# A change to a kernel

A Trainium2 kernel in raw Bass. Each change is traced through the code before it is run; then its result is given, and at the end why.

## The inputs

From the reference program:

~~~python
D_MODEL = 1024
BATCH = 1
SEQ = 128
DEPTH = 2
DEC_BATCH = 1
DEC_SEQ = 256
PAST_LEN = 128
GRID_W = 64
HEAD_DIM = 64
DIFF_HEADS = 4
GQA_HEADS = 8
GQA_KV_HEADS = 2
GQA_GROUP = GQA_HEADS // GQA_KV_HEADS
DIFF_WIDTH = DIFF_HEADS * 2 * HEAD_DIM
GQA_WIDTH = GQA_HEADS * HEAD_DIM
KV_WIDTH = GQA_KV_HEADS * HEAD_DIM
MIX_WIDTH = DIFF_WIDTH + GQA_WIDTH
IN_COLS = 3 * DIFF_WIDTH + GQA_WIDTH + 2 * KV_WIDTH
IN_SPLITS = (DIFF_WIDTH, 2 * DIFF_WIDTH, 3 * DIFF_WIDTH,
             3 * DIFF_WIDTH + GQA_WIDTH, 3 * DIFF_WIDTH + GQA_WIDTH + KV_WIDTH)
D_FF = 2816
N_EXPERTS = 8
TOP_K = 2
N_DENSE = (DEPTH + 1) // 2
N_MOE = DEPTH // 2
Q_BLOCK = 128
ROPE_THETA = 10000.0
EPS = 1e-6
DEEPNORM_ALPHA = (2 * DEPTH) ** 0.25
DEEPNORM_BETA = (8 * DEPTH) ** -0.25
kernel_name = "hybrid_diffusion_diffattn_gqa_moe_step"
~~~

The reference program's inputs, by name, type and shape:

~~~text
x_prompt: float32 [1, 128, 1024]
x_sample: float32 [1, 256, 1024]
cache_a_k: float32 [1, 2, 128, 4, 2, 64]
cache_a_v: float32 [1, 2, 128, 4, 128]
cache_b_k: float32 [1, 2, 128, 2, 64]
cache_b_v: float32 [1, 2, 128, 2, 64]
c: float32 [1, 1024]
c_ctx: float32 [1024]
w_ada: float32 [2, 1024, 6144]
b_ada: float32 [2, 6144]
w_in: float32 [2, 1024, 2304]
w_out: float32 [2, 1024, 1024]
diff_lambda: float32 [2, 4, 64]
diff_subln: float32 [2, 128]
qk_norm_gain: float32 [2, 2, 64]
ln_gain: float32 [2, 2, 1024]
ln_bias: float32 [2, 2, 1024]
w_ffn_gate: float32 [1, 1024, 2816]
w_ffn_up: float32 [1, 1024, 2816]
w_ffn_down: float32 [1, 2816, 1024]
w_router: float32 [1, 1024, 8]
w_moe_gate: float32 [1, 8, 1024, 2816]
w_moe_up: float32 [1, 8, 1024, 2816]
w_moe_down: float32 [1, 8, 2816, 1024]
~~~

## The kernel

This version passes the check below. Parts that the changes do not touch are left out, as marked.

~~~python
import math
from contextlib import ExitStack
import numpy as np
import concourse.bass as bass
from concourse import mybir
F32 = mybir.dt.float32
F32R = mybir.dt.float32r
I32 = mybir.dt.int32
ALU = mybir.AluOpType
ACT = mybir.ActivationFunctionType
AX = mybir.AxisListType.X
P = 128
D = 1024
KD = D // P
DEPTH = 2
NT = 3
HD = 64
DH, GH, GKV = 4, 8, 2
# ... lines 19 to 24 left out
FC = 256
NCH = F // FC
NE = 8
GRID_W = 64
EPS = 1e-6
ALPHA = (2 * DEPTH) ** 0.25
# ... lines 31 to 33 left out
GU_SLOTS = 3
D_SLOTS = 3
# ... lines 36 to 42 left out
C_ID, C_UP, C_ONES = 0, 128, 256
C_COS, C_SIN = 384, 512
C_SEL = 640
C_PIECE = 896
C_LOW = 920
# ... lines 48 to 53 left out
C_ORDER = C_LEVEL + 11
C_END = C_ORDER + 3 * 8
SLOTS_PADDED = 1152
FS = 512
NSUPER = 6
RING = 11
GRANULES = 33
# ... lines 61 to 65 left out
STEPS = 33
HELD = 4
TABLE = 10
T_KIND, T_BASE, T_REST, T_PART, T_ROW, T_EVEN, T_ODD = [TABLE * k for k in range(7)]
# ... lines 70 to 75 stand in the diff
    return [(GRANULES * turn + 6 * sc, sc, (turn + sc) % 2 if sc < NSUPER - 1 else turn)
            for turn in range(2) for sc in range(NSUPER)]
def blocks_of(groups, tail, partner):
    out = [(0, P * g, 2 * g, 0) for g in range(groups)]
    if tail:
        out.append((tail, P * groups, 2 * groups, 0))
    if partner:
        out.append((partner, WIDEST, 2 * groups + (tail > 0), 1))
    return out
def steps_of(blocks, paired):
    out = []
    for n, (at, sc, role) in enumerate(supers_of(paired)):
        mine = [b for b, block in enumerate(blocks) if block[3] == role]
        full = [b for b in mine if blocks[b][0] == 0]
# ... lines 90 to 97 stand in the diff
def gu_granule(at, sc, kc):
    return (at + kc // 2, kc % 2) if sc < NSUPER - 1 else (at + kc // 4, kc % 4)
def d_granule(at, sc, f):
    return at + (4 + f // 2 if sc < NSUPER - 1 else 2), f % 2
def granule_of(pos):
    sc, q = divmod(pos, 6)
    kind = "gu" if q < (4 if sc < NSUPER - 1 else 2) else "d"
# ... lines 105 to 110 left out
def step_shape(sc, kind):
    last = sc == NSUPER - 1
    if kind == 0:
        return P, FC
    if kind == 2:
        return P, P if last else FC
    return 64 if last else P, P
SINGLES = [(0, 1, 0), (0, 2, 0), (1, 0, 0), (1, 1, 0), (1, 2, 0), (2, 0, 0), (2, 1, 0), (2, 2, 0), (3, 0, 0)]
VARIANTS = SINGLES + [(groups, tail, partner) for groups in (1, 2) for tail in range(3) for partner in (1, 2)]
def shape_constants():
# ... lines 121 to 131 left out
    pos = np.arange(2 * P)
# ... lines 133 to 158 left out
def build(nc, x_prompt, x_sample, cache_a_k, cache_a_v, cache_b_k, cache_b_v, c, c_ctx, w_ada,
# ... lines 160 to 163 left out
    with ctx:
        def sb(name, shape, dt=F32):
            return ctx.enter_context(nc.sbuf_tensor(name, shape, dt))
        def sb_two(name, shape):
            with nc.sbuf_tensor(name, shape, F32) as values:
                pass
            return values, sb(name + "_parts", shape, F32R)
        def sem(name):
# ... lines 172 to 178 stand in the diff
        qkv = qkv_flat[:, 0:NT * COLS].rearrange("p (i d) -> p i d", i=NT)
        scratch, scratch_parts = sb_two("scratch", [P, KD * SLOTS_PADDED])
        cache_a = sb("cache_a", [P, 2, DW])
        small = sb("small", [P, 1152])
# ... lines 183 to 194 stand in the diff
        lam_exp = sb("lam_exp", [P, 2])
        neg_lam = sb("neg_lam", [P, 1])
        subln = small[:, 896:1024]
        qk_gain = small[:, 1024:1152].rearrange("p (a d) -> p a d", a=2)
# ... lines 199 to 207 left out
        mv = sb("mv", [P, 2])
        mv_end = sb("mv_end", [P, NT, 2])
        shift = sb("shift", [P, NT])
        w_rt = sb("w_rt", [P, KD, NE])
# ... lines 212 to 218 stand in the diff
        gates = sb("gates", [P, NT, NE])
        gsum = sb("gsum", [P, NT])
        slot_of = sb("slot_of", [P, NT, NE])
        where = sb("where", [P, NT, 2])
# ... lines 223 to 232 left out
        row_gate = sb("row_gate", [P, 2, NT])
        row_at = sb("row_at", [P, 2, NT], I32)
        wanted = sb("wanted", [P, 2, NE])
        ahead_of = sb("ahead_of", [P, 2, NE])
        counted = sb("counted", [P, 4])
        alone = sb("alone", [P, 2, NE])
# ... lines 239 to 245 stand in the diff
        proj_w_hi = d_ring_parts
        out_w_hi = scratch_parts[:, 0:2048]
        proj_in_hi = scratch_parts[:, 5632:8704].rearrange("p (k t) -> p k t", k=KD)
        pT = scratch[:, 7168:8704].rearrange("p (s c k) -> p s c k", s=2, c=2)
        hT_all = scratch[:, :].rearrange("p (k t) -> p k t", k=KD)
        hid_e = cst[:, C_IOTA:C_IOTA + 512].rearrange("p (s f) -> p s f", s=2)
        hidT_e = cst[:, C_COS:C_COS + 512].rearrange("p (s f) -> p s f", s=2)
# ... lines 253 to 256 left out
        hidT_lo = scratch_parts[:, 8064:8576].rearrange("p (s f t) -> p s f t", s=2, f=2)
        o_flat = o[:, :, :].rearrange("p i d -> p (i d)")
        ffn_in_hi = o_parts[:, :, :].rearrange("p i d -> p (i d)").rearrange("p (k t) -> p k t", k=KD)
# ... lines 260 to 266 stand in the diff
        pick_first = hT[:, :, :].rearrange("p k t -> p (k t)")[:, 0:NT * HALF_SLOTS].rearrange("p (i t) -> p i t", i=NT)
        mixed_end = hT[:, :, :].rearrange("p k t -> p (k t)")[:, 0:D]
        turned = small[:, 0:4 * NE * NE].rearrange("p (n a e) -> p n a e", n=4, a=NE)
        compared = small[:, 4 * NE * NE:6 * NE * NE].rearrange("p (n a e) -> p n a e", n=2, a=NE)
        in_turn = small[:, 6 * NE * NE:7 * NE * NE].rearrange("p (a e) -> p a e", a=NE)
        before = small[:, 7 * NE * NE:8 * NE * NE].rearrange("p (a e) -> p a e", a=NE)
        rope_a = o_flat[:, 0:512]
        rope_b = o_flat[:, 512:1024]
# ... lines 275 to 280 stand in the diff
        late_rows = y_sb
        y_rows = nc.dram_tensor("y_rows", (ROWS_MAX + 4 * P, D), F32, kind="Internal").ap()
        ps = ctx.enter_context(nc.psum_tensor("ps", [P, 8, 512], F32))
        ident = cst[:, C_ID:C_ID + P]
# ... lines 285 to 289 left out
        gu_landed = [sem(f"gu_landed{k}") for k in range(GU_SLOTS)]
        d_landed = [sem(f"d_landed{k}") for k in range(D_SLOTS)]
# ... lines 292 to 323 left out
        gu_mm = sem("gu_mm")
# ... lines 325 to 327 left out
        hidT_copied = sem("hidT_copied")
        hidT_rest = sem("hidT_rest")
# ... lines 330 to 350 left out
        gather_mm = sem("gather_mm")
        gather_act = sem("gather_act")
        gather_dve = sem("gather_dve")
        slots_cleared = sem("slots_cleared")
        ring_landed = [sem(f"ring_landed{k}") for k in range(RING)]
        gu_freed = sem("gu_freed")
        d_freed = sem("d_freed")
        hTg_act = sem("hTg_act")
        hTg_dve = sem("hTg_dve")
        hTg_rest_act = sem("hTg_rest_act")
        hTg_rest_dve = sem("hTg_rest_dve")
        y_mm = sem("y_mm")
# ... lines 363 to 368 stand in the diff
        early_landed = [sem(f"early_landed{i}") for i in range(NT)]
        late_landed = [sem(f"late_landed{i}") for i in range(NT)]
        shift_ready = sem("shift_ready")
# ... lines 372 to 379 left out
        DENSE = NT * NCH
# ... lines 381 to 396 left out
        gu_value, used = [], [0] * GU_SLOTS
# ... lines 398 to 433 left out
        def expert_loop(eng, at_top, run):
            on = [eng.engine]
            name = f"experts_{eng.engine.name}"
            count = nc.alloc_registers(f"{name}_t", engines=on)
            nc.regs_mov(count, 0)
            nc.br(f"{name}_top", engines=on)
            ahead = []
            last = len(VARIANTS) - 1
# ... lines 442 to 472 left out
        def _(sp):
# ... lines 474 to 509 left out
            def freed(t, pos):
                kind, _, _, k = granule_of(pos)
# ... lines 512 to 539 left out
            for i in range(NT):
                sp.wait_ge(out_ready[i], 1)
                dst = y_prompt[0] if i == 0 else y_sample[0][P * (i - 1):P * i, :]
# ... lines 543 to 545 left out
        def _(pool):
# ... lines 547 to 565 left out
            def load_ln(l, which):
                dst = ln_rows(2 * l + which)
                pool.dma_start(dst[0], ln_gain[l, which].partition_broadcast(P)).then_inc(ln_loaded, 16)
                pool.dma_start(dst[1], ln_bias[l, which].partition_broadcast(P)).then_inc(ln_loaded, 16)
            pool.memset(cond[:, :, :], 0.0).then_inc(pads_cleared, 1)
            pool.memset(bada[:, :], 0.0).then_inc(pads_cleared, 1)
# ... lines 572 to 574 left out
            pool.dma_start(bada[0:12, :], b_ada[0].rearrange("(j n) -> j n", n=512)).then_inc(bada_loaded, 16)
            pool.dma_start(cst[:, :], consts).then_inc(first_loaded, 16)
# ... lines 577 to 579 left out
            for l in range(DEPTH):
# ... lines 581 to 601 left out
                if l == 0:
                    pool.wait_ge(ada_mm, 12)
                    pool.dma_start(bada[0:12, :], b_ada[1].rearrange("(j n) -> j n", n=512)).then_inc(bada_loaded, 16)
# ... lines 605 to 607 left out
                else:
                    pool.wait_ge(gather_mm, 16)
                if l == 0:
                    rstds(3, 1)
# ... lines 612 to 623 stand in the diff
                pool.tensor_tensor(rstd[:, i:i + 1], var_in[:, i:i + 1], neg_half[:, i:i + 1],
                                   ALU.pow).then_inc(rstd_ready, 1)
                if i == 0:
                    pool.wait_ge(ln_loaded, 128)
# ... lines 628 to 633 left out
        def _(act):
            def copy_ada_row(l, j):
                a = 12 * l + j
                act.wait_ge(ada_mm, a + 1)
                if j >= 10:
                    dst = gate2_rows[:, j - 10, :]
                    if l:
                        act.wait_ge(ada_expanded, 16)
                else:
                    dst = ada_row[:, :]
                    if a:
                        act.wait_ge(ada_expanded, 16 * l + ada_expands_before(j))
                act.activation(dst, ps[:, piece_bank(l, j), :], ACT.Copy).then_inc(ada_row_copied, 1)
            def split_proj_weight(l, h):
                k, value, _, hi = proj_half(l, h)
# ... lines 649 to 658 left out
                act.activation(hi, value, ACT.Copy).then_inc(weight_hi, 1)
            def split_ffn_weight(q):
                ch, part = divmod(q, 3)
                value, _, hi = ffn_part(q)
                if part < 2:
                    k = dense_gu + ch
                    act.wait_ge(gu_landed[gu_slot[k]], gu_value[k])
                    if ch >= 2:
                        act.wait_ge(gu_mm, NT * (ch - 1))
# ... lines 668 to 709 left out
            def copy_qkv(l, place):
                n = ORDER[place]
                c0, w = PIECE_COLS[n]
                for i in range(NT):
                    q = 15 * l + 3 * place + i
                    act.wait_ge(qkv_mm, q + 1)
                    dst, src = qkv[:, i, c0:c0 + w], ps[:, (3 * place + i) % 4, 0:w]
                    if n == 3:
                        dst = dst.rearrange("p (h g d) -> p g h d", g=GKV, d=HD)
                        src = src.rearrange("p (g h d) -> p g h d", g=GKV, d=HD)
                    act.activation(dst, src, ACT.Copy).then_inc(qkv_copied, 1)
            def copy_qt(l, gs):
                for g in gs:
# ... lines 723 to 725 left out
                    dst = {0: qT[:, 0:4, t0:t0 + P], 1: kT[:, 0:4, t0:t0 + P], 3: qT[:, 4:8, t0:t0 + P],
# ... lines 727 to 838 left out
            for n, k in enumerate(HALF_ORDER):
                act.wait_ge(hTok_mm, n + 1)
                act.activation(h_hi[:, k // 2, 512 * (k % 2):512 * (k % 2) + 512], ps[:, 1 + k, :],
                               ACT.Copy).then_inc(hTok_hi, 1)
# ... lines 843 to 845 left out
            def columns(base, rest, part):
                act.activation(hT[:, 0:4, 0:P], hT_all[:, 0:4, bass.ds(base, P)], ACT.Copy).then_inc(hTg_act, 1)
                act.activation(hT[:, 0:4, P:WIDEST], hT_all[:, 0:4, bass.ds(rest, WIDEST - P)], ACT.Copy)
                act.activation(hT[:, 0:4, WIDEST:TOKENS], hT_all[:, 0:4, bass.ds(part, TOKENS - WIDEST)],
                               ACT.Copy).then_inc(hTg_rest_act, 1)
            for m in range(0, 16, 2):
                if m == 8:
                    act.wait_ge(pick_ready, 2)
                    act.wait_ge(gather_act, 4)
                    act.wait_ge(gather_dve, 4)
                    columns(0, P, WIDEST)
                act.wait_ge(gather_mm, m + 1)
                act.activation(hT_all[:, m % KD, HALF_SLOTS * (m // KD):HALF_SLOTS * (m // KD) + HALF_SLOTS], ps[:, GATHER_BANKS[m % 4], 0:HALF_SLOTS],
                               ACT.Copy).then_inc(gather_act, 1)
            act.wait_ge(gather_act, 8)
            act.wait_ge(gather_dve, 8)
            act.wait_ge(slots_cleared, 1)
            act.wait_ge(rows_cleared, 16 * -(-ROWS_MAX // P))
            act.wait_ge(sched_ready, 1).then_inc(rows_out, STORES)
            act.wait_ge(sched_ready, 1).then_inc(y_act, HELD)
            def expert(t, ng, tail, partner):
                turns = 2 if partner else 1
                s0 = t * STEPS + DENSE
                blocks = blocks_of(ng, tail, partner)
                steps = steps_of(blocks, partner > 0)
                _, ends = ends_of(steps, blocks)
                def counted_to(k):
                    return 1 if k < len(steps) - 1 else 1 + turns * STEPS - len(steps)
                def silu_step(k):
                    _, _, sc, b, _ = steps[k]
                    rows, f = step_shape(sc, blocks[b][0])
                    act.wait_ge(gu_mm, s0 + (k + 1))
                    act.activation(hid_e[0:rows, k % 2, 0:f], ps[0:rows, 6 + k % 2, 0:f], ACT.Silu).then_inc(
                        sil_ready, counted_to(k))
# ... lines 880 to 888 stand in the diff
                                  for at, w in ((T_BASE, P), (T_REST, WIDEST - P), (T_PART, TOKENS - WIDEST))]
                        if partner:
                            act.wait_ge(gu_mm, s0 + turns * STEPS).then_inc(hTg_act, 1)
                            act.wait_ge(gu_mm, s0 + turns * STEPS).then_inc(hTg_rest_act, 1)
# ... lines 893 to 899 stand in the diff
                y0 = t * HELD + HELD * (turns - 1)
                act.wait_ge(rows_out, t * STORES + STORES)
                for n, k in enumerate(sorted(ends)):
                    b = ends[k]
                    kind, _, bank, _ = blocks[b]
                    count = 1 if n < len(blocks) - 1 else turns * HELD - len(blocks) + 1
                    act.wait_ge(y_mm, y0 + (n + 1))
# ... lines 907 to 912 left out
                    ins.then_inc(y_act, count)
                act.wait_ge(y_act, t * HELD + HELD * (turns + 1))
                act.wait_ge(y_dve, t * HELD + HELD * (turns + 1))
                left = STORES * turns
                for b, (kind, _, _, role) in enumerate(blocks):
                    tall = {0: P, 1: 32, 2: 64}[kind]
                    row = rows[role] + (0 if role else P * b)
                    act.dma_start(y_rows[bass.ds(row, tall), :], y_sb[0:tall, b, :]).then_inc(rows_out, 16)
                    left -= 16
                if left:
# ... lines 923 to 928 stand in the diff
            for i in range(NT):
                act.wait_ge(shift_ready, i + 1)
                act.activation(x[:, i, :], x[:, i, :], ACT.Identity, bias=shift[:, i:i + 1],
                               scale=rstd[:, i:i + 1]).then_inc(normed, 1)
        @block.vector
        def _(dve):
# ... lines 935 to 945 left out
            def copy_expansion(l, k):
                dve.wait_ge(ada_expanded, 16 * l + k + 1)
                if k < 4 or 8 <= k < 12:
                    j = k if k < 4 else k - 2
                    s = j // 2 if j < 4 else j // 2 - 1
                    dst = mod[:, s, 4 * (j % 2):4 * (j % 2) + 4, :]
# ... lines 952 to 958 left out
            def weight_rest(value, lo, hi):
                n_weight[0] += 1
                dve.wait_ge(weight_hi, n_weight[0])
                dve.tensor_tensor(lo, value, hi.bitcast(F32), ALU.subtract).then_inc(weight_lo, 1)
            def input_rest(dst, value, hi):
                n_input[0] += 1
                dve.wait_ge(input_hi, n_input[0])
                dve.tensor_tensor(dst, value, hi.bitcast(F32), ALU.subtract).then_inc(input_lo, 1)
# ... lines 967 to 1402 left out
            dve.tensor_reduce(row_gate[:, 0, :], gates[:, :, :], AX, ALU.add)
            link(dve.tensor_scalar(row_f[:, :, :], row_f[:, :, :], -1.0, None, ALU.add))
            dve.tensor_copy(row_at[:, :, :], row_f[:, :, :]).then_inc(rows_placed, 1)
            dve.wait_ge(slots_cleared, 1)
            dve.wait_ge(gather_dve, 8)
            dve.wait_ge(gather_act, 8)
            dve.wait_ge(sched_ready, 1).then_inc(y_dve, HELD)
# ... lines 1410 to 1419 stand in the diff
                s0 = t * STEPS + DENSE
# ... lines 1421 to 1430 stand in the diff
                        if partner:
                            dve.wait_ge(gu_mm, s0 + k).then_inc(hTg_dve, 1)
                            dve.wait_ge(gu_mm, s0 + k).then_inc(hTg_rest_dve, 1)
                    dve.wait_ge(sil_ready, s0 + (k + 1))
# ... lines 1435 to 1444 stand in the diff
                for n, k in enumerate(sorted(ends)):
                    b = ends[k]
                    kind, _, bank, _ = blocks[b]
                    count = 1 if n < len(blocks) - 1 else turns * HELD - len(blocks) + 1
                    dve.wait_ge(y_mm, y0 + (n + 1))
                    if kind == 0:
                        ins = dve.tensor_copy(y_sb[:, b, 512:1024], ps[:, bank + 1, :])
# ... lines 1452 to 1457 left out
                    ins.then_inc(y_dve, count)
            def first_product(t, variant):
                with dve.If(variant > 1):
                    dve.wait_ge(sil_ready, t * STEPS + (DENSE + 1))
                    dve.tensor_tensor(hid_e[:, 0, 0:FC], hid_e[:, 0, 0:FC], ps[:, 6, FC:2 * FC], ALU.mult).then_inc(hid_ready, 1)
            expert_loop(dve, first_product, expert)
            def last_rows(i):
                dve.wait_ge(late_landed[i], 16)
# ... lines 1466 to 1485 left out
            dve.wait_ge(folded, 2 * NT)
# ... lines 1487 to 1498 left out
        def _(pe):
# ... lines 1500 to 1518 left out
            def ada_expand(l, k):
# ... lines 1520 to 1525 left out
                else:
                    half, cd = k % 4 // 2, k % 2
# ... lines 1528 to 1690 left out
            for l in range(DEPTH):
# ... lines 1692 to 1735 left out
                for i in range(NT):
                    t = slice(P * i, P * i + P)
                    for n in range(2):
                        for kc in range(KD):
                            _, _, lo, hi = proj_half(l, 10 + 2 * n + kc // 4)
# ... lines 1741 to 1817 left out
            for hf in range(2):
                pe.wait_ge(pick_ready, hf + 1)
                for kc in range(KD):
                    m = KD * hf + kc
                    if m >= 4:
                        pe.wait_ge(gather_dve if m % 2 else gather_act, (m - 4) // 2 + 1)
# ... lines 1824 to 1830 left out
                    ins.then_inc(gather_mm, 1)
            pe.wait_ge(sched_ready, 1)
            def expert(t, ng, tail, partner):
                turns = 2 if partner else 1
                s0 = t * STEPS + DENSE
                blocks = blocks_of(ng, tail, partner)
# ... lines 1837 to 1842 stand in the diff
                        pe.wait_ge(ring_landed[pos % RING], t * (32 * (GRANULES // RING)) + 32 * (pos // RING + 1))
                def ends_super(k):
                    return k + 1 == len(steps) or steps[k + 1][0] > steps[k][0]
                def ends_granule(k, q):
                    users = [m for m, (n, _, _, b, h) in enumerate(steps)
                             if n == steps[k][0] and (blocks[b][0] or h == q)]
                    return k == users[-1]
                def counted_to(k):
                    return 1 if k < len(steps) - 1 else 1 + turns * STEPS - len(steps)
                def gate_up_of(k, half):
                    _, at, sc, b, h = steps[k]
                    kind, col, _, _ = blocks[b]
                    w = FS if sc < NSUPER - 1 else FC
                    nk = 2 if sc < NSUPER - 1 else 4
                    last_user = ends_super(k)
                    frees_first = k == 1 and half == 0 and ends_super(0)
                    bank = 6 + k % 2
                    for kc in range(4 * half, 4 * half + 4):
                        pos, r = gu_granule(at, sc, kc)
                        landed(pos)
                        wt = ring[pos % RING].rearrange("p (k a f) -> p k a f", k=nk, a=2)[:, r, :, :]
                        st, sp_ = kc == 0, kc == KD - 1
                        first = None
# ... lines 1866 to 1868 left out
                        elif kind == 2:
                            f = w // 2
                            for j in range(2):
# ... lines 1872 to 1874 left out
                                first = first or ins
                        else:
                            for j in range(w // P):
# ... lines 1878 to 1880 left out
                                first = first or ins
                        if frees_first and kc == 0:
                            first.then_inc(gu_freed, 1)
                        if last_user and r == nk - 1 and not sp_:
                            ins.then_inc(gu_freed, 1)
                    if half:
                        ins.then_inc(gu_mm, counted_to(k))
                def turn_of(k):
                    _, _, sc, b, _ = steps[k]
                    _, f = step_shape(sc, blocks[b][0])
                    pe.wait_ge(hid_ready, s0 + (k + 1))
                    for q in range(f // P):
                        ins = pe.transpose(ps[:, 6 + k % 2, P * q:P * q + P], hid_e[:, k % 2, P * q:P * q + P], ident)
                    ins.then_inc(hidT_mm, counted_to(k))
                def down_of(k):
                    n_super, at, sc, b, h = steps[k]
                    kind, _, bank, _ = blocks[b]
                    w = FS if sc < NSUPER - 1 else FC
                    pe.wait_ge(hidT_copied, s0 + (k + 1))
                    frees = k + 1 < len(steps) and ends_super(k + 1)
                    fs = range(2 * h, 2 * h + 2) if kind == 0 else range(w // P)
                    for f in fs:
                        pos, r = d_granule(at, sc, f)
                        landed(pos)
                        wt = ring[pos % RING][:, D * r:D * r + D]
                        st, sp_ = k in starts and f == fs[0], k in ends and f == fs[-1]
                        if kind == 0:
                            for n in range(2):
                                ins = pe.matmul(ps[:, bank + n, :], hidT_e[:, k % 2, P * (f - fs[0]):P * (f - fs[0]) + P],
                                                wt[:, 512 * n:512 * n + 512], start=st, stop=sp_)
                                if frees and f == fs[0] and n == 0:
                                    ins.then_inc(gu_freed, 1)
                        elif kind == 2:
                            c = P * (f % 2) + 64 * (f // 2) if w == FS else 64 * f
                            for n in range(2):
                                ins = pe.matmul(ps[64 * n:64 * n + 64, bank, :], hidT_e[:, k % 2, c:c + 64],
                                                wt[:, 512 * n:512 * n + 512], start=st, stop=sp_)
                                if frees and f == fs[0] and n == 0:
                                    ins.then_inc(gu_freed, 1)
                        else:
                            for n in range(4):
                                ins = pe.matmul(ps[32 * n:32 * n + 32, bank, 0:256], hidT_e[:, k % 2, 32 * f:32 * f + 32],
                                                wt[:, 256 * n:256 * n + 256], start=st, stop=sp_)
                                if frees and f == fs[0] and n == 0:
                                    ins.then_inc(gu_freed, 1)
                        if r == 1 and sc < NSUPER - 1 and ends_granule(k, f // 2):
# ... lines 1927 to 1951 stand in the diff
                            pe.wait_ge(gather_act, 8)
# ... lines 1953 to 1959 stand in the diff
                    pe.wait_ge(hTg_dve, t + 1)
                    for kc in range(KD):
                        pos, r = gu_granule(0, 0, kc)
                        if r == 0:
                            pe.wait_ge(ring_landed[pos], t * (32 * (GRANULES // RING)) + 32)
                        wt = ring[pos].rearrange("p (k a f) -> p k a f", k=2, a=2)[:, r, :, :]
                        ins = pe.matmul(ps[:, 6, :].rearrange("p (a f) -> p a f", a=2), hT[:, kc, 0:P], wt[:, :, 0:FC],
                                        start=(kc == 0), stop=(kc == KD - 1))
                    ins.then_inc(gu_mm, 1)
# ... lines 1969 to 1976 left out
def kernel(**inputs):
# ... lines 1978 to 1984 left out
    for name, a in arrays.items():
        args.append(nc.dram_tensor(name, a.shape, mybir.dt.from_np(a.dtype), kind="ExternalInput").ap())
    for i, shape in enumerate(_OUTS):
        args.append(nc.dram_tensor(f"out_{i}", shape, F32, kind="ExternalOutput").ap())
# ... lines 1989 to 1991 left out
~~~

## The check

Each version is built for the chip and then run in the instruction-level simulator with its race detector on. The run must end, and the outputs must be finite and agree with the reference within bounds. A version can fail by a data race, a semaphore race, a deadlock, NaN or inf, wrong values, a read of memory that it has not written, or a refusal by the build. The simulator fills memory that was never written with NaN and refuses most reads of bytes that still belong to an earlier tile.

## Change 1, to the kernel above

~~~diff
--- before.py
+++ after.py
@@ -70,6 +70,10 @@
 ROWS_MAX = 1248
 STORES = 48
 WIDEST = 320
+HI_SLOTS = 7
+SUBS = 66
+RAWS = 7
+RESTS = 22
 def supers_of(paired):
     if not paired:
         return [(6 * sc, sc, 0) for sc in range(NSUPER)]
@@ -90,8 +94,45 @@
         small = [b for b in mine if blocks[b][0]]
         halves = [[(n, at, sc, b, h) for b in full] for h in range(2 if sc < NSUPER - 1 else 1)]
         small = [(n, at, sc, b, 0) for b in small]
-        out += halves[0][:1] + small + halves[0][1:] + [q for half in halves[1:] for q in half]
+        first = halves[0][:1] if n == 0 else []
+        out += first + small + halves[0][len(first):] + [q for half in halves[1:] for q in half]
     return out
+def is_split(ng):
+    return ng in (1, 2)
+def subs_of(steps, blocks):
+    out, place = [], {}
+    last = {step[0:1] + step[4:5]: k for k, step in enumerate(steps) if blocks[step[3]][0] == 0}
+    for k in range(1, len(steps) + 1):
+        new = []
+        for kind, m, count in (("gu", k, 4), ("d", k - 1, 2)):
+            if 0 < m < len(steps):
+                n, at, sc, b, h = steps[m]
+                if blocks[b][0] == 0 and (kind, n, h) not in place:
+                    new.append(((last[n, h] + (kind == "d"), kind == "d"), kind, count, n, at, sc, h))
+        for _, kind, count, n, at, sc, h in sorted(new):
+            place[kind, n, h] = len(out)
+            out += [(kind, k, n, at, sc, h, j) for j in range(count)]
+    return out, place
+def raw_steps(steps, blocks):
+    gate_up, down, count = {0: 0}, {}, 0
+    for k, (n, _, _, b, _) in enumerate(steps):
+        if blocks[b][3] == 0 and (blocks[b][0] or (k == 0 and sum(1 for q in blocks if q[0] == 0) > 1)):
+            gate_up[n] = k
+            down[n] = count
+            count += 1
+    return gate_up, down, count
+def split_steps(steps, blocks):
+    return [k for k, step in enumerate(steps) if k and blocks[step[3]][0] == 0]
+def sub_view(buffers, sub):
+    kind, _, _, at, sc, h, j = sub
+    if kind == "d":
+        pos, r = d_granule(at, sc, 2 * h + j)
+        return pos, buffers[pos % RING][:, D * r:D * r + D].rearrange("p (q f) -> p q f", q=4)
+    if sc < NSUPER - 1:
+        pos = at + j
+        return pos, buffers[pos % RING].rearrange("p (q f) -> p q f", q=4)[:, :, FC * h:FC * h + FC]
+    pos = at + j // 2
+    return pos, buffers[pos % RING][:, D * (j % 2):D * (j % 2) + D].rearrange("p (q f) -> p q f", q=4)
 def ends_of(steps, blocks):
     users = [[k for k, step in enumerate(steps) if step[3] == b] for b in range(len(blocks))]
     return {u[0]: b for b, u in enumerate(users)}, {u[-1]: b for b, u in enumerate(users)}
@@ -172,7 +213,7 @@
             return ctx.enter_context(nc.semaphore(name))
         gu_ring, gu_ring_parts = sb_two("gu_ring", [P, GU_SLOTS, KD * 512])
         d_ring, d_ring_parts = sb_two("d_ring", [P, D_SLOTS, 2 * D])
-        cst = sb("cst", [P, C_END])
+        cst, cst_parts = sb_two("cst", [P, C_END])
         x = sb("x", [P, NT, D])
         hT, hT_parts = sb_two("hT", [P, KD, TOKENS])
         qkv_flat, qkv_flat_parts = sb_two("qkv", [P, 8192])
@@ -183,12 +224,12 @@
         cache_b = small[:, 0:2 * KVW].rearrange("p (a d) -> p a d", a=2)
         o, o_parts = sb_two("o", [P, NT, D])
         gate = sb("gate", [P, 2, D])
-        ada_row = sb("ada_row", [P, 512])
+        ada_rows_two, ada_rows_parts = sb_two("ada_rows_two", [P, 1024])
+        ada_row, bada = ada_rows_two[:, 0:512], ada_rows_two[:, 512:1024]
         gate2_rows = sb("gate2_rows", [P, 2, 512])
         mod = sb("mod", [P, 4, KD, 2])
         cond_raw = sb("cond_raw", [P, 2, KD])
         cond = small[:, 256:512].rearrange("p (k c) -> p k c", k=KD)
-        bada = sb("bada", [P, 512])
         lam_in = small[:, 512:768].rearrange("p (a d) -> p a d", a=4)
         lam_tmp = small[:, 768:896].rearrange("p (a d) -> p a d", a=2)
         lam_sum = sb("lam_sum", [P, 2])
@@ -212,7 +253,7 @@
         logit = sb("logit", [P, NT, NE])
         top = sb("top", [P, NT])
         expo = sb("expo", [P, NT, NE])
-        pairs = sb("pairs", [P, 2, NT * NE * NE])
+        pairs, pairs_parts = sb_two("pairs", [P, 2, NT * NE * NE])
         pair, pair2 = pairs[:, 0, :], pairs[:, 1, :]
         place = sb("place", [P, NT, NE])
         chosen = sb("chosen", [P, NT, NE])
@@ -239,7 +280,7 @@
         leads = sb("leads", [P, NE])
         table_f = sb("table_f", [P, 7, TABLE])
         sched = sb("sched", [P, 7 * TABLE], I32)
-        squares = sb("squares", [P, 768])
+        squares, squares_parts = sb_two("squares", [P, 1024])
         qT = scratch[:, 0:3072].rearrange("p (h t) -> p h t", h=8)
         kT = scratch[:, 3072:5632].rearrange("p (h t) -> p h t", h=5)
         prob = scratch[:, 5632:7168].rearrange("p (s c k) -> p s c k", s=2, c=2)
@@ -260,7 +301,10 @@
         ln_par = o_flat[:, 0:2 * D].rearrange("p (a d) -> p a d", a=2)
         mixed = o_flat[:, 2 * D:3 * D]
         pick = o_parts[:, :, :].rearrange("p i d -> p (i d)")[:, 0:NT * SLOTS].rearrange("p (i t) -> p i t", i=NT)
-        early_rows = o
+        early_rows = small[:, 0:D]
+        hT_hi = o_parts[:, :, :].rearrange("p i d -> p (i d)")[:, 0:2 * D].rearrange("p (k t) -> p k t", k=KD)
+        hidT_hi_e = cst_parts[:, C_COS:C_COS + 512].rearrange("p (s f) -> p s f", s=2)
+        hidT_lo_e = [cst_parts[:, C_UP:C_UP + 256], pairs_parts[:, :, :].rearrange("p a q -> p (a q)")[:, 0:256]]
         ln_par_first = [qkv_flat[:, 6144:7168], cache_a[:, :, :].rearrange("p a d -> p (a d)")]
         ln_par_dense = [qkv_flat[:, 6144:7168], gate2_rows[:, :, :].rearrange("p a d -> p (a d)")]
         ln_par_end = [cache_a[:, :, :].rearrange("p a d -> p (a d)"), gate2_rows[:, :, :].rearrange("p a d -> p (a d)")]
@@ -275,6 +319,11 @@
         ffn_w_hi = [qkv_flat_parts[:, 0:6144], scratch_parts[:, 0:6144]]
         ring = ([gu_ring[:, k // 2, 2048 * (k % 2):2048 * (k % 2) + 2048] for k in range(2 * GU_SLOTS)]
                 + [d_ring[:, k, :] for k in range(D_SLOTS)] + [qkv_flat[:, 0:2048], qkv_flat[:, 2048:4096]])
+        ring_parts = ([gu_ring_parts[:, k // 2, 2048 * (k % 2):2048 * (k % 2) + 2048] for k in range(2 * GU_SLOTS)]
+                      + [d_ring_parts[:, k, :] for k in range(D_SLOTS)]
+                      + [qkv_flat_parts[:, 0:2048], qkv_flat_parts[:, 2048:4096]])
+        hi_slots = ([o_parts[:, 2, :], ada_rows_parts[:, :], squares_parts[:, :]]
+                    + [qkv_flat_parts[:, 4096 + D * j:4096 + D * j + D] for j in range(4)])
         h_hi = qkv_flat_parts[:, 0:NT * D].rearrange("p (i d) -> p i d", i=NT)
         h_lo = qkv_flat_parts[:, 4096:4096 + NT * D].rearrange("p (i d) -> p i d", i=NT)
         y_sb = qkv_flat[:, 4096:4096 + HELD * D].rearrange("p (b d) -> p b d", b=HELD)
@@ -363,6 +412,12 @@
         y_act = sem("y_act")
         y_dve = sem("y_dve")
         folded = sem("folded")
+        hT_hi_ready = sem("hT_hi_ready")
+        hT_lo_ready = sem("hT_lo_ready")
+        sub_hi = sem("sub_hi")
+        sub_lo = sem("sub_lo")
+        sub_used = sem("sub_used")
+        raw_down = sem("raw_down")
         rows_out = sem("rows_out")
         rows_cleared = sem("rows_cleared")
         rows_placed = sem("rows_placed")
@@ -612,12 +667,18 @@
                 else:
                     load_ln(1, 1)
             pool.wait_ge(rows_placed, 1)
-            for when, dst, landed in ((0, early_rows, early_landed), (1, late_rows, late_landed)):
-                pool.wait_ge(rows_out, STORES * (NE + when))
-                for i in range(NT):
-                    pool.indirect_dma_start(dst[:, i, :], None, y_rows[0:ROWS_MAX, :],
-                                            bass.IndirectOffsetOnAxis(ap=row_at[:, when, i:i + 1], axis=0)
-                                            ).then_inc(landed[i], 16)
+            pool.wait_ge(rows_out, STORES * NE)
+            for i in range(NT):
+                if i:
+                    pool.wait_ge(folded, 2 * i)
+                pool.indirect_dma_start(early_rows, None, y_rows[0:ROWS_MAX, :],
+                                        bass.IndirectOffsetOnAxis(ap=row_at[:, 0, i:i + 1], axis=0)
+                                        ).then_inc(early_landed[i], 16)
+            pool.wait_ge(rows_out, STORES * (NE + 1))
+            for i in range(NT):
+                pool.indirect_dma_start(late_rows[:, i, :], None, y_rows[0:ROWS_MAX, :],
+                                        bass.IndirectOffsetOnAxis(ap=row_at[:, 1, i:i + 1], axis=0)
+                                        ).then_inc(late_landed[i], 16)
             for i in range(NT):
                 n_rstd[0] += 1
                 pool.wait_ge(var_ready, n_rstd[0])
@@ -880,9 +941,32 @@
                 def copy_turned(k):
                     _, _, sc, b, _ = steps[k]
                     _, n = step_shape(sc, blocks[b][0])
+                    dst = hidT_hi_e if k in in_parts else hidT_e
                     act.wait_ge(hidT_mm, s0 + (k + 1))
-                    act.activation(hidT_e[:, k % 2, 0:n], ps[:, 6 + k % 2, 0:n], ACT.Copy).then_inc(
+                    act.activation(dst[:, k % 2, 0:n], ps[:, 6 + k % 2, 0:n], ACT.Copy).then_inc(
                         hidT_copied, counted_to(k))
+                in_parts = split_steps(steps, blocks) if is_split(ng) else []
+                subs = subs_of(steps, blocks)[0] if is_split(ng) else []
+                seen = set()
+                def split_high(i):
+                    pos, raw = sub_view(ring, subs[i])
+                    if pos not in seen:
+                        seen.add(pos)
+                        act.wait_ge(ring_landed[pos % RING], t * (32 * (GRANULES // RING)) + 32 * (pos // RING + 1))
+                    if i == 0:
+                        act.wait_ge(rows_out, t * STORES + STORES)
+                    if i >= HI_SLOTS:
+                        act.wait_ge(sub_used, t * SUBS + (i - HI_SLOTS + 1))
+                    act.activation(hi_slots[i % HI_SLOTS].rearrange("p (q f) -> p q f", q=4), raw, ACT.Copy).then_inc(
+                        sub_hi, 1 if i < len(subs) - 1 else 1 + turns * SUBS - len(subs))
+                def subs_before(k):
+                    return [i for i, sub in enumerate(subs) if sub[1] == k]
+                if not subs:
+                    act.wait_ge(gather_mm, 16).then_inc(sub_hi, turns * SUBS)
+                if turns > (ng > 0):
+                    act.wait_ge(gather_mm, 16).then_inc(hT_hi_ready, turns - (ng > 0))
+                for i in subs_before(1):
+                    split_high(i)
                 for k in range(1 if ng else 0, len(steps) + 1):
                     if k == len(steps):
                         places = [act.value_load(sched[0:1, bass.ds(t + (at + turns), 1)], min_val=0, max_val=SLOTS_PADDED - w)
@@ -893,7 +977,13 @@
                     if k:
                         copy_turned(k - 1)
                     if k < len(steps):
+                        ahead = subs_before(k + 1)
+                        early = ahead[:2] if len(ahead) > 2 else []
+                        for i in early:
+                            split_high(i)
                         silu_step(k)
+                        for i in ahead[len(early):]:
+                            split_high(i)
                 columns(*places)
                 rows = [act.value_load(sched[0:1, bass.ds(t + (T_ROW + role), 1)], min_val=0, max_val=ROWS_MAX)
                         for role in range(turns)]
@@ -923,6 +1013,10 @@
                     act.wait_ge(y_act, t * HELD + HELD * (turns + 1)).then_inc(rows_out, left)
             def first_silu(t, variant):
                 with act.If(variant > 1):
+                    act.wait_ge(hTg_rest_act, t + 1)
+                    act.wait_ge(hTg_dve, t + 1)
+                    act.wait_ge(hTg_rest_dve, t + 1)
+                    act.activation(hT_hi, hT[:, :, 0:2 * P], ACT.Copy).then_inc(hT_hi_ready, 1)
                     act.wait_ge(gu_mm, t * STEPS + (DENSE + 1))
                     act.activation(hid_e[:, 0, 0:FC], ps[:, 6, 0:FC], ACT.Silu).then_inc(sil_ready, 1)
             expert_loop(act, first_silu, expert)
@@ -1410,10 +1504,10 @@
             dve.wait_ge(rows_placed, 1)
             def fold(i):
                 dve.wait_ge(early_landed[i], 16)
-                dve.scalar_tensor_tensor(out=early_rows[:, i, :], in0=early_rows[:, i, :], scalar=row_gate[:, 0, i:i + 1],
+                dve.scalar_tensor_tensor(out=early_rows, in0=early_rows, scalar=row_gate[:, 0, i:i + 1],
                                          in1=gate[:, min(i, 1), :], op0=ALU.mult, op1=ALU.mult).then_inc(folded, 1)
                 dve.wait_ge(folded, 2 * i + 1)
-                dve.scalar_tensor_tensor(out=x[:, i, :], in0=x[:, i, :], scalar=ALPHA, in1=early_rows[:, i, :],
+                dve.scalar_tensor_tensor(out=x[:, i, :], in0=x[:, i, :], scalar=ALPHA, in1=early_rows,
                                          op0=ALU.mult, op1=ALU.add).then_inc(folded, 1)
             def expert(t, ng, tail, partner):
                 turns = 2 if partner else 1
@@ -1421,10 +1515,53 @@
                 blocks = blocks_of(ng, tail, partner)
                 steps = steps_of(blocks, partner > 0)
                 _, ends = ends_of(steps, blocks)
+                in_parts = split_steps(steps, blocks) if is_split(ng) else []
+                subs = subs_of(steps, blocks)[0] if is_split(ng) else []
+                raw_gate_up, raw_downs, _ = raw_steps(steps, blocks)
+                waited = set()
+                def split_low(i):
+                    _, raw = sub_view(ring, subs[i])
+                    _, low = sub_view(ring_parts, subs[i])
+                    kind, _, n, _, _, _, _ = subs[i]
+                    if (kind, n) not in waited:
+                        waited.add((kind, n))
+                        if kind == "gu" and n in raw_gate_up:
+                            dve.wait_ge(gu_mm, s0 + (raw_gate_up[n] + 1))
+                        if kind == "d" and n in raw_downs:
+                            dve.wait_ge(raw_down, t * RAWS + (raw_downs[n] + 1))
+                    dve.wait_ge(sub_hi, t * SUBS + (i + 1))
+                    dve.tensor_tensor(low, raw, hi_slots[i % HI_SLOTS].rearrange("p (q f) -> p q f", q=4).bitcast(F32),
+                                      ALU.subtract).then_inc(
+                                          sub_lo, 1 if i < len(subs) - 1 else 1 + turns * SUBS - len(subs))
+                def subs_before(k):
+                    return [i for i, sub in enumerate(subs) if sub[1] == k]
+                def turned_rest(k):
+                    n = step_shape(steps[k][2], 0)[1]
+                    dve.wait_ge(hidT_copied, s0 + (k + 1))
+                    dve.tensor_tensor(hidT_lo_e[k % 2][:, 0:n], ps[:, 6 + k % 2, 0:n],
+                                      hidT_hi_e[:, k % 2, 0:n].bitcast(F32), ALU.subtract).then_inc(
+                                          hidT_rest, 1 if k != in_parts[-1] else 1 + turns * RESTS - len(in_parts))
+                if subs:
+                    dve.wait_ge(hT_hi_ready, t + 1)
+                    dve.wait_ge(gu_mm, s0 + 1)
+                    dve.tensor_tensor(hT_parts[:, :, 0:P * ng], hT[:, :, 0:P * ng], hT_hi[:, :, 0:P * ng].bitcast(F32),
+                                      ALU.subtract).then_inc(hT_lo_ready, turns)
+                    for i in subs_before(1):
+                        split_low(i)
+                else:
+                    dve.wait_ge(gather_mm, 16).then_inc(sub_lo, turns * SUBS)
+                    dve.wait_ge(gather_mm, 16).then_inc(hidT_rest, turns * RESTS)
+                    dve.wait_ge(gather_mm, 16).then_inc(hT_lo_ready, turns)
                 for k, (_, _, sc, b, _) in enumerate(steps):
                     rows, f = step_shape(sc, blocks[b][0])
                     if k == 0 and ng:
                         continue
+                    if k - 1 in in_parts:
+                        turned_rest(k - 1)
+                    ahead = subs_before(k + 1)
+                    early = ahead[:2] if len(ahead) > 2 else []
+                    for i in early:
+                        split_low(i)
                     if k == len(steps) - 1:
                         places = [dve.value_load(sched[0:1, bass.ds(t + (at + turns), 1)], min_val=0, max_val=SLOTS_PADDED - w)
                                   for at, w in ((T_BASE, P), (T_REST, WIDEST - P), (T_PART, TOKENS - WIDEST))]
@@ -1435,10 +1572,14 @@
                     dve.tensor_tensor(hid_e[0:rows, k % 2, 0:f], hid_e[0:rows, k % 2, 0:f],
                                       ps[0:rows, 6 + k % 2, f:2 * f], ALU.mult).then_inc(
                                           hid_ready, 1 if k < len(steps) - 1 else 1 + turns * STEPS - len(steps))
+                    for i in ahead[len(early):]:
+                        split_low(i)
                     if 3 <= k <= 5 and not partner:
                         with dve.If(t == NE - 1):
                             fold(k - 3)
                 first_columns(places[0])
+                if len(steps) - 1 in in_parts:
+                    turned_rest(len(steps) - 1)
                 other_columns(*places[1:])
                 y0 = t * HELD + HELD * (turns - 1)
                 dve.wait_ge(rows_out, t * STORES + STORES)
@@ -1837,6 +1978,66 @@
                 steps = steps_of(blocks, partner > 0)
                 starts, ends = ends_of(steps, blocks)
                 seen = set()
+                in_parts = split_steps(steps, blocks) if is_split(ng) else []
+                subs, sub_at = subs_of(steps, blocks) if is_split(ng) else ([], {})
+                _, raw_downs, n_raw = raw_steps(steps, blocks)
+                def ready(i):
+                    pe.wait_ge(sub_lo, t * SUBS + (i + 1))
+                def used(ins, i):
+                    ins.then_inc(sub_used, 1 if i < len(subs) - 1 else 1 + turns * SUBS - len(subs))
+                def high_and_low(i, r):
+                    c = slice(512 * r, 512 * r + 512)
+                    low = sub_view(ring_parts, subs[i])[1][:, 2 * r:2 * r + 2, :]
+                    return hi_slots[i % HI_SLOTS][:, c].rearrange("p (a f) -> p a f", a=2), low
+                def last_in_parts(k):
+                    return blocks[steps[k][3]][1] == P * (ng - 1)
+                def gate_up_in_parts(k, half):
+                    n, _, sc, b, h = steps[k]
+                    col = blocks[b][1]
+                    nk = 2 if sc < NSUPER - 1 else 4
+                    bank = ps[:, 6 + k % 2, :].rearrange("p (a f) -> p a f", a=2)
+                    for kc in range(4 * half, 4 * half + 4):
+                        i = sub_at["gu", n, h] + kc // 2
+                        if kc % 2 == 0:
+                            ready(i)
+                        w_hi, w_lo = high_and_low(i, kc % 2)
+                        t_hi, t_lo = hT_hi[:, kc, col:col + P], hT_parts[:, kc, col:col + P]
+                        pe.matmul(bank, t_hi, w_hi, start=(kc == 0), stop=False)
+                        ins = pe.matmul(bank, t_lo, w_hi, start=False, stop=False)
+                        if kc % 2 and last_in_parts(k):
+                            used(ins, i)
+                        ins = pe.matmul(bank, t_hi, w_lo, start=False, stop=(kc == KD - 1))
+                        if ends_super(k) and kc % nk == nk - 1 and kc < KD - 1:
+                            ins.then_inc(gu_freed, 1)
+                    if half:
+                        ins.then_inc(gu_mm, counted_to(k))
+                def down_in_parts(k):
+                    n_super, _, sc, b, h = steps[k]
+                    bank = blocks[b][2]
+                    pe.wait_ge(hidT_rest, DENSE + t * RESTS + (in_parts.index(k) + 1))
+                    frees = k + 1 < len(steps) and ends_super(k + 1)
+                    for j in range(2):
+                        i = sub_at["d", n_super, h] + j
+                        ready(i)
+                        t_hi = hidT_hi_e[:, k % 2, P * j:P * j + P]
+                        t_lo = hidT_lo_e[k % 2][:, P * j:P * j + P]
+                        for c in range(2):
+                            w_hi, w_lo = high_and_low(i, c)
+                            out = ps[:, bank + c, :].rearrange("p (a f) -> p a f", a=2)
+                            st, sp_ = k in starts and j == 0, k in ends and j == 1
+                            ins = pe.matmul(out, t_hi, w_hi, start=st, stop=False)
+                            if frees and j == 0 and c == 0:
+                                ins.then_inc(gu_freed, 1)
+                            ins = pe.matmul(out, t_lo, w_hi, start=False, stop=False)
+                            if c and last_in_parts(k):
+                                used(ins, i)
+                            ins = pe.matmul(out, t_hi, w_lo, start=False, stop=sp_)
+                    if sc < NSUPER - 1 and last_in_parts(k):
+                        ins.then_inc(d_freed, 1)
+                    if sc == NSUPER - 1 and partner and last_in_parts(k):
+                        ins.then_inc(y_mm, HELD)
+                    elif k == max(ends):
+                        ins.then_inc(y_mm, HELD)
                 def landed(pos):
                     if pos not in seen:
                         seen.add(pos)
@@ -1927,25 +2128,38 @@
                             ins.then_inc(d_freed, 1)
                     if sc == NSUPER - 1 and n_super < len(supers_of(partner > 0)) - 1 and ends_granule(k, 0):
                         ins.then_inc(y_mm, HELD)
+                    if in_parts and n_super in raw_downs and blocks[b][3] == 0 and (k or ng > 1):
+                        done = raw_downs[n_super] if k else 0
+                        ins.then_inc(raw_down, 1 if done < n_raw - 1 else 1 + turns * RAWS - n_raw)
                     if partner and k == max(ends):
                         ins.then_inc(y_mm, HELD)
-                    elif k in ends and not partner:
+                    elif k in ends and not partner and not in_parts:
                         ins.then_inc(y_mm, 1 if k < max(ends) else HELD - len(blocks) + 1)
                 if ng == 0:
                     pe.wait_ge(hTg_act, t + 1)
                     pe.wait_ge(hTg_dve, t + 1)
+                if not in_parts:
+                    pe.wait_ge(gather_act, 8).then_inc(sub_used, turns * SUBS)
+                if not in_parts or n_raw == 0:
+                    pe.wait_ge(gather_act, 8).then_inc(raw_down, turns * RAWS)
                 for k in range(len(steps) + 1):
                     if k == 1:
                         pe.wait_ge(hTg_rest_act, t + 1)
                         pe.wait_ge(hTg_rest_dve, t + 1)
+                    if in_parts and k == in_parts[0]:
+                        pe.wait_ge(hT_lo_ready, t + 1)
                     if k == 0 and ng:
                         seen.update(gu_granule(0, 0, kc)[0] for kc in range(KD))
                         continue
-                    if k < len(steps):
+                    if k in in_parts:
+                        gate_up_in_parts(k, 0)
+                    elif k < len(steps):
                         gate_up_of(k, 0)
                     if k:
                         turn_of(k - 1)
-                    if k < len(steps):
+                    if k in in_parts:
+                        gate_up_in_parts(k, 1)
+                    elif k < len(steps):
                         gate_up_of(k, 1)
                     if k:
                         if k == 1:
@@ -1953,7 +2167,10 @@
                             pe.wait_ge(gather_dve, 8)
                             pe.wait_ge(y_act, t * HELD + HELD)
                             pe.wait_ge(y_dve, t * HELD + HELD)
-                        down_of(k - 1)
+                        if k - 1 in in_parts:
+                            down_in_parts(k - 1)
+                        else:
+                            down_of(k - 1)
             def first_step(t, variant):
                 with pe.If(variant > 1):
                     pe.wait_ge(hTg_act, t + 1)
~~~

### Trace

1. Hunks in diff order.
 - Constants `HI_SLOTS=7`, `SUBS=66`, `RAWS=7`, `RESTS=22`.
 - `steps_of` puts small blocks first in every super after 0. New helpers are `is_split`, `subs_of`, `raw_steps`, `split_steps` and `sub_view`.
 - `cst`, `pairs` and `squares` become two-typed, and `squares` grows 768 to 1024. `ada_row` and `bada` share `ada_rows_two`.
 - `early_rows` moves from `o` to `small[:, 0:D]`. New views: `hT_hi`, `hidT_hi_e`, `hidT_lo_e`, `ring_parts`, `hi_slots`.
 - Six semaphores are added.
 - Pool: early gathers are serialized on `folded`.
 - Act: high parts. Vector: low parts in place, `turned_rest`, `fold`. PE: three-product gate/up and down, with new counts.

2. Views. For `sc<5`, a gate/up sub j is granule `at+j`, seen as q=4 (k,a) by f=512 and cut to `FC*h`: [P,4,256]. `high_and_low(i,r)` takes high columns 512r..512r+511 and low q=2r,2r+1, which is kc=2j+r, gate and up. For sc=5, `D*(j%2)` covers two kc of 512. A down sub is row f=2h+j, and q pairs give 512 columns per c. All match the `wt` layouts in `gate_up_of` and `down_of`.

3. Counts. Subs for ng=1: super 0 has only h=1 (step 0 is excluded by `0 < m`), 6; supers 1..4 give 48; super 5 gives 6; total 60. For ng=2, super 0 gains h=0: 66 = `SUBS`. Rests: ng=2 gives 22-1=21, ng=1 gives 10; the last increment pads to 22. Raws: six small steps plus step 0 for ng=2 is 7, giving a last increment of 1. With ng=2 and no tail, n_raw=1 and step 0 adds 7. With ng=1 and no tail, n_raw=0 and the filler adds `turns*RAWS`. Every semaphore advances by turns times its constant.

4. Are slots freed in index order? ng=2, super 0: steps 0 b0h0, 1 b1h0, 2 b0h1, 3 b1h1. Subs at k=1: gu h0 (0-3). At k=2 the sort keys are d h0 (2,True) and gu h1 (3,False), so d is 4-5 and gu is 6-9. PE frees gu h0 in `gate_up(1)`, d h0 in `down(1)` (trip 2), gu h1 in `gate_up(3)`. Order agrees. ng=1 middle trip a: gu key (a,False), d key (a,True); PE does gate/up then down. Agrees.

5. Can seven slots deadlock? Work for k+1 is split in trip k, when PE can complete `gate_up(k)` and `down(k-1)` without `silu(k)`. ng=2 steady state: 4 live gu plus 2 d, or 2 live d plus 4 gu, is 6. ng=1: 0 live plus 6. All are at most 7, so `sub_used >= t*SUBS+(i-6)` is always reachable.

6. Can the early pair block? At trip 1 with ng=2, the pair is d h0. Vector waits on `raw_down` from `down_of(0)`, PE trip 1. That needs `hid_ready` 1 from `first_product` and `hidT_copied` from `copy_turned(0)`, which act issues before its early pair. With a small at trip s, gu subs wait for `gu_mm` s+1, and PE reaches that before any subs of s+1. In trip k vector issues `turned_rest(k-1)` first, so `down(k-1)` is not starved. No cycle.

7. Ring capacity. Early gu of super n+1 needs pos up to 6n+9, hence pos 6n-2 freed, which belongs to super n-1. Those are freed by `gu_freed`/`d_freed` before. Fine with `RING=11`.

8. Does the in-place low overwrite raw data still wanted? Small steps come before the halves; `waited` makes vector wait on `raw_gate_up[n]` and `raw_downs[n]`, the last raw reader in each. For super 0 with ng=2 and a tail, `down[0]` ends at 1, after both step 0 and the small. `sub_hi` orders act's raw read first. With ng=1, granule at+4 (h=0) of super 0 has no sub. Partner supers have no full blocks.

9. Frees. ng=1 with tail, super 0: `ends_granule(k,0)` holds for the small, and q=1 ends at the h=1 step, which frees through `last_in_parts`. ng=2 frees at b1. Each granule is freed once. `gu_freed` skips kc=7 and the previous step's down supplies it, as in `down_of`.

10. `hT` lows cover columns 0:128*ng. Vector waits `hT_hi_ready` and `gu_mm >= s0+1`, so raw step 0 has read them. Small columns start at 128*ng and the partner's at 320. PE waits `hT_lo_ready`. The next `columns` follows `hidT_mm` of the last step, hence all gate/up.

11. PSUM. `turned_rest(k)` reads bank 6+k%2 after act's copy completes. PE rewrites that bank at `gate_up(k+2)`, after `down_in_parts(k)` waited on `hidT_rest`. Act's `silu(k+1)` uses the other bank. The Trainium skill's PSUM page makes bank and quadrant the unit of collision; no pair meets. In down, only the first high product carries `start`, and it covers all 512 columns, so later products accumulate on set bits.

12. Do the slots in `qkv_flat[4096:]` clash with `y_sb`? Act waits `rows_out >= t*STORES+STORES` before sub 0, so prior stores landed in full. At the end, `y_mm` rises once by `HELD` at `max(ends)`, a full step since smalls go first. y copies therefore follow every slot read. Paired: n=5 supplies the first `HELD`, the partner's last step the second, and y0 includes the first. Correct.

13. `hT_hi` and slot 0 lie in `o_parts`, over `pick`. Act waits `gather_act` 8 and `gather_dve` 8 before the loop, the latter after `gather_mm` 16. `hidT_lo_e[0]` covers C_UP and C_ONES; `ident` at 0:128 survives. Printed lines show no later use of the two; omitted lines cannot be checked.

14. `hT_hi_ready`: `first_silu` adds 1 for ng>0, and the filler adds `turns-(ng>0)`. ng=0 gives 1, a paired run gives 2. Right. `hidT_rest` starts at `DENSE` only if the dense part, partly left out, adds one per step. The naming fits the other counters, but it is not shown.

15. Early rows: gather 0 needs `rows_out` 8*48, seven experts stored. `fold(0)` raises `folded` to 2 and gather 1 waits 2; gather 2 waits 4. One buffer is reused only after its second read. `fold` at trips 3,4,5 waits on gathers that need only earlier folds. Vector's uses of `small` precede `rows_placed`.

16. Legality. High parts are written as float32r by act, lows by vector with one PSUM input at most. No DMA touches PSUM. `squares` adds 1 KiB per partition; the total cannot be formed.

17. Weighing: no fault was found. The riskiest access is the low part written over raw ring weights, closed by `dve.wait_ge(raw_down, ...)`, the `gu_mm` wait and `sub_hi`. Residual risk sits in omitted reads of C_UP/C_ONES, the `hidT_rest` base and space. The forecast is a pass.

Verdict before the run: it passes the check (chance of passing: 77 in 100).

### Result

The version passed the check. It also gave the right result on a Trainium2 chip.

## Why change 1 passed

A near version failed with a data race:

~~~text
RaceCondition: Single-core race (core 0)
WRITE(qkv_parts) without proper synchronization with prior op READ(qkv_parts) which is PE instruction #5402, but this WRITE is only synchronized with PE instructions through #5393.
Prior Instruction I-46699 :  PE Matmult out=[dt.float32@ps_set+3072:[[4096, 128], [1, 512]]] in=[dt.float32r@qkv_parts_set+5120:[[8192, 128], [1, 512]], dt.float32r@hT_parts_set+128:[[3072, 128], [1, 128]]] start_tensor_calc=False stop_tensor_calc=False tile_size=(128, 128) tile_position=(0, 0) 
[cut]
~~~

From that version to this one:

~~~diff
--- before.py
+++ after.py
@@ -102,11 +102,15 @@
 def subs_of(steps, blocks):
     out, place = [], {}
+    last = {step[0:1] + step[4:5]: k for k, step in enumerate(steps) if blocks[step[3]][0] == 0}
     for k in range(1, len(steps) + 1):
+        new = []
         for kind, m, count in (("gu", k, 4), ("d", k - 1, 2)):
             if 0 < m < len(steps):
                 n, at, sc, b, h = steps[m]
                 if blocks[b][0] == 0 and (kind, n, h) not in place:
-                    place[kind, n, h] = len(out)
-                    out += [(kind, k, n, at, sc, h, j) for j in range(count)]
+                    new.append(((last[n, h] + (kind == "d"), kind == "d"), kind, count, n, at, sc, h))
+        for _, kind, count, n, at, sc, h in sorted(new):
+            place[kind, n, h] = len(out)
+            out += [(kind, k, n, at, sc, h, j) for j in range(count)]
     return out, place
 def raw_steps(steps, blocks):
~~~

`sub_used` only counts. Act reuses a slot after `act.wait_ge(sub_used, t * SUBS + (i - HI_SLOTS + 1))`, so the wait is sound only if PE frees subs in index order. The line that ensures this is `for _, kind, count, n, at, sc, h in sorted(new):`, keyed on the last step that uses each sub, plus one for a down. This rule comes from the code.

The near version numbered gate/up before down within a trip. Take ng=2 with a tail. Step 2 is the last h=0 step, and steps 3 and 4 are the h=1 steps. Gate/up h=1 then held subs 4 to 7 and down h=0 held 8 and 9, yet PE frees that down in trip 3 and gate/up h=1 only in step 4. Sub 11 shares slot 4 and waits for a count of 5. Gate/up h=0 gives 4 and the first down sub gives the fifth, so sub 4 is overwritten too early.

The message fits. `qkv_parts_set+5120` is slot 4, `hT_parts_set+128` is block 1 at kc=0, and `ps_set+3072` is bank 6, as for step 4. The writer is not printed; it is likely act's `split_high` of sub 11 or a later instance of the same pattern.

With the sort, down h=0 takes 4 and 5 and gate/up h=1 takes 6 to 9.

The trace in hindsight. Step 4 decided it: it asked whether slots are freed in index order and closed the question with the sort keys (2,True) and (3,False). Step 5 adds that seven slots suffice. Step 17 ranked the raw overwrite as riskiest, while the near version broke at the slot order. Steps 13, 14 and 16 left doubts on omitted lines: later reads of `C_UP`/`C_ONES`, the `DENSE` base of `hidT_rest`, and space. The pass settles that the build fits and that the checked run met no fault from the other two; variants that the inputs did not select are not run.

To carry over. When a ring of buffers is released through one counting semaphore, compare the order in which entries are numbered with the order in which the consumer last uses them, including where two kinds are produced in the same trip.
